# A change to a kernel

A Trainium2 kernel in raw Bass for eight cores. Each change is traced through the code before it is run; then its result is given, and at the end why.

## The inputs

From the reference program:

~~~python
D_MODEL = 2048
BATCH = 2
SEQ = 4096
DEPTH = 4
PLE_DIM = 256
ATTN_WIDTH = D_MODEL // 2
POOL_WIDTH = D_MODEL - ATTN_WIDTH
HEAD_DIM = 64
N_HEADS = ATTN_WIDTH // HEAD_DIM
N_KV_HEADS = max(1, N_HEADS // 8)
KV_GROUP = N_HEADS // N_KV_HEADS
WINDOW = 128
BLOCK = WINDOW
POOL_WINDOWS = (2, 4, 8, 16)
N_POOL_GROUPS = len(POOL_WINDOWS)
POOL_GROUP_DIM = POOL_WIDTH // N_POOL_GROUPS
REL_BUCKETS = 32
REL_MAX_DIST = 128
LN_EPS = 1e-5
DEEPNORM_ALPHA = (2.0 * DEPTH) ** 0.25
DEEPNORM_BETA = (8.0 * DEPTH) ** -0.25
Q_COLS = N_HEADS * HEAD_DIM
KV_COLS = N_KV_HEADS * HEAD_DIM
SPLIT_SIZES = (Q_COLS, KV_COLS, KV_COLS, ATTN_WIDTH, POOL_WIDTH, POOL_WIDTH)
SPLIT_POINTS = tuple(int(c) for c in np.cumsum(SPLIT_SIZES)[:-1])
IN_COLS = int(sum(SPLIT_SIZES))
def setup_inputs(seed: int = 0) -> dict:
    key = jax.random.key(seed)
    ks = jax.random.split(key, 14)
    f32 = jnp.float32
    x = jax.random.normal(ks[0], (BATCH, SEQ, D_MODEL), f32)
    p = jax.random.normal(ks[1], (DEPTH, BATCH, SEQ, PLE_DIM), f32)
    w_in = jax.random.normal(ks[2], (DEPTH, D_MODEL, IN_COLS), f32) * D_MODEL ** -0.5
    b_in = jax.random.normal(ks[3], (DEPTH, IN_COLS), f32) * 0.02
    w_out = jax.random.normal(ks[4], (DEPTH, D_MODEL, D_MODEL), f32) * (D_MODEL ** -0.5 * DEEPNORM_BETA)
    attn_sinks = jax.random.normal(ks[5], (DEPTH, N_HEADS), f32) * 0.5
    rel_bias = jax.random.normal(ks[6], (REL_BUCKETS, N_HEADS), f32) * 0.1
    w_pool = jax.random.normal(ks[7], (DEPTH, N_POOL_GROUPS, POOL_GROUP_DIM, POOL_GROUP_DIM), f32) * POOL_GROUP_DIM ** -0.5
    pool_scale = 1.0 + 0.1 * jax.random.normal(ks[8], (DEPTH, POOL_WIDTH), f32)
    w_ple = jax.random.normal(ks[9], (DEPTH, PLE_DIM, D_MODEL), f32) * PLE_DIM ** -0.5
    w_gate_ple = jax.random.normal(ks[10], (DEPTH, D_MODEL, D_MODEL), f32) * D_MODEL ** -0.5
    ln_gain = 1.0 + 0.02 * jax.random.normal(ks[11], (DEPTH, D_MODEL), f32)
    ln_bias = 0.02 * jax.random.normal(ks[12], (DEPTH, D_MODEL), f32)
    return {"x": x, "p": p, "w_in": w_in, "b_in": b_in, "w_out": w_out,
            "attn_sinks": attn_sinks, "rel_bias": rel_bias, "w_pool": w_pool,
            "pool_scale": pool_scale, "w_ple": w_ple, "w_gate_ple": w_gate_ple,
            "ln_gain": ln_gain, "ln_bias": ln_bias}
~~~

## The kernel

This version passes the check below. Parts that the changes do not touch are left out, as marked.

~~~python
import math
from contextlib import ExitStack
import numpy as np
import concourse.bass as bass
import concourse.mybir as mybir
from concourse.bass_utils import run_bass_kernel_spmd
F32 = mybir.dt.float32
BF16 = mybir.dt.bfloat16
U8 = mybir.dt.uint8
I32 = mybir.dt.int32
AF = mybir.ActivationFunctionType
ALU = mybir.AluOpType
AX = mybir.AxisListType
ESZ = {F32: 4, BF16: 2, U8: 1, I32: 4}
D = 2048
DC = 16
DEPTH = 4
B, S = 2, 4096
NCORES = 8
CHUNK = 1024
HALO = 512
T = CHUNK + HALO
NBLK = T // 128
KEEP = (NBLK - 1) * 128
ALPHA = (2.0 * DEPTH) ** 0.25
LN_EPS = 1e-5
SPLIT = 7
POOL_WINDOWS = (2, 4, 8, 16)
BIG = 1e30
NA = 34
CHUNK_AT = {"k": 0, "v": 1, "q": 2, "ga": 10, "u": 18, "gp": 26}
C_Q, C_K, C_GA, C_U, C_GP, C_PS, C_GAIN, C_BIAS, NCOL = 0, 8, 9, 17, 25, 33, 41, 57, 73
NSLOT = 5
ARENA_BYTES = 211456
class Arena:
    def __init__(self, tensor, size):
        self.t = tensor
        self.size = size
        self.top = 0
    def alloc(self, nbytes):
        off = (self.top + 31) // 32 * 32
        self.top = off + nbytes
        assert self.top <= self.size, ("SBUF arena overflow", self.top, self.size)
        return off
    def view(self, off, shape, dtype):
        n = int(np.prod(shape)) * ESZ[dtype]
        v = self.t[:, off:off + n].bitcast(dtype)
        if len(shape) == 1:
            return v
        names = "abcde"[:len(shape)]
        pat = "p (" + " ".join(names) + ") -> p " + " ".join(names)
        kw = {names[i]: shape[i] for i in range(len(shape) - 1)}
        return v.rearrange(pat, **kw)
    def new(self, shape, dtype):
        n = int(np.prod(shape)) * ESZ[dtype]
        off = self.alloc(n)
        return self.view(off, shape, dtype)
class Signal:
    def __init__(self, nc, stack, name, keys):
        self.sem = stack.enter_context(nc.semaphore(name))
        self.at = {k: i + 1 for i, k in enumerate(keys)}
        self.n = 0
    def __getitem__(self, key):
        return self.sem, self.at[key]
    def up(self, key):
        self.n += 1
        assert self.at[key] == self.n, key
        return self.sem, 1
class Landing:
    def __init__(self, nc, stack, name):
        self.sem = stack.enter_context(nc.semaphore(name))
        self.n = 0
    def up(self):
        self.n += 1
        return self.sem, 16
    def nth(self, n):
        return self.sem, 16 * n
class Slot:
    def __init__(self, kind, idx):
        self.kind, self.idx = kind, idx
        self.map = []
        self.score, self.turn, self.value = [], [], []
class Pass:
    def __init__(self, l, half):
        self.l, self.half = l, half
        self.b0, self.b1 = (l + 1, SPLIT) if half == "A" else (SPLIT, NBLK)
        self.nb = self.b1 - self.b0
        self.N = 128 * self.nb
        self.hal = 128 if half == "A" else 0
        self.wide = self.hal + self.N
        self.x0 = 128 * (self.b0 - 1)
        self.key0 = 0 if half == "A" else 1
# ... lines 93 to 120 left out
def pool_steps(p):
    return [2 + 2 * (pg + 2) + (2 if p.half == "A" else 0) - (0 if p.half == "A" else 1) for pg in range(4)]
def splits(n):
    return [(a, min(a + 512, n)) for a in range(0, n, 512)]
def build_program(n_layers):
    L = n_layers
    assert L == DEPTH
    nc = bass.Bass("TRN2", target_bir_lowering=False)
    def dram(name, shape, kind="ExternalInput"):
        return nc.dram_tensor(name, list(shape), F32, kind=kind).ap()
# ... lines 131 to 139 left out
    vbias_d = dram("vbias", [128, L * 128])
    bias_d = dram("bias", [128, 16 * 256])
    mask_d = dram("mask", [128, 256])
    flag_d = dram("flag", [128, 8])
# ... lines 144 to 146 left out
    stack = ExitStack()
    arena_t = stack.enter_context(nc.sbuf_tensor("arena", [128, ARENA_BYTES], U8))
    psum_t = stack.enter_context(nc.psum_tensor("psum", [128, 8, 512], F32))
    A = Arena(arena_t, ARENA_BYTES)
    x_off = A.alloc(DC * KEEP * 4)
    X = A.view(x_off, [DC, KEEP], F32)
    rxh = A.alloc(24576)
    rab = A.alloc(24576)
    ET = A.new([16, 256], BF16)
    KT = A.new([7 * 128], BF16)
    VT = A.new([7, 128], BF16)
    WS = A.new([NSLOT, 2048], BF16)
    Q_off = A.alloc(2 * 1280)
    SC = A.new([2, 2, 257], F32)
    PR = A.new([2, 2, 256], BF16)
    PTT = A.new([2, 2, 256], BF16)
    gt_off = A.alloc(5 * 2560)
    u_off = A.alloc(2624)
    t_off = A.alloc(2 * 1344)
    pt_off = A.alloc(2560)
    WE = A.new([2, 256], BF16)
    WP = A.new([512], BF16)
    COLS = A.new([L, NCOL], F32)
    HALF = A.new([L, 24], F32)
    SINK = A.new([L, 8, 2], F32)
    VB = A.new([L, 128], F32)
    FLAG = A.new([8], F32)
    NEGF = A.new([1], F32)
    INVC = A.new([4, 16], F32)
    IDF = A.new([128], F32)
    IDENT = A.new([128], BF16)
    ONEF = A.new([128], F32)
    ONE = A.new([2], BF16)
    NEGM = A.new([2, 2], F32)
    SUM = A.new([2, 2], F32)
    REC = A.new([2, 2], F32)
    UC = A.new([8, 16], F32)
    ST = A.new([16], F32)
    VAR, TMP, RS, MR = (A.new([8], F32) for _ in range(4))
    def ring(s):
        return psum_t[:, 2 * s:2 * s + 2, :].rearrange("p a b -> p (a b)")
    score_bank = psum_t[:, 4:6, :]
    spare_bank = psum_t[:, 4:6, :].rearrange("p a b -> p (a b)")
    turn_bank = psum_t[:, 6, 0:256].bitcast(BF16).rearrange("p (a b) -> p a b", a=2)
    stat_bank = psum_t[:, 6, :]
    value_bank = psum_t[:, 7, :]
    passes = [Pass(l, h) for l in range(L) for h in "AB"]
    first, final = passes[0], passes[-1]
    no = {p: i for i, p in enumerate(passes)}
    def prev(p):
        return passes[no[p] - 1] if no[p] else None
    def xh(p, dc, a, b):
        if p is first:
            return A.view(x_off, [DC, KEEP * 2], BF16)[:, dc, KEEP * 2 - p.wide + a:KEEP * 2 - p.wide + b]
        return A.view(rxh, [DC, p.wide], BF16)[:, dc, a:b]
    def ab(p, j):
        return A.view(rab, [DC, p.N], BF16)[:, j, :]
    def big_tile(p, k):
        if p is first:
            return A.view(gt_off + k * 3072 if k < 4 else rxh, [768], F32)
        return A.view(gt_off + k * 2560, [p.N], F32)
    def gate_a(p, j):
        return big_tile(p, j % 2)
    def th_tile(p):
        return big_tile(p, 2)
    def gate_p(p, jb):
        return big_tile(p, 3 + jb % 2)
    def q_tile(p, j):
        if p is first:
            return A.view(rxh + 3072 + (j % 2) * 1536, [768], BF16)
        return A.view(Q_off + (j % 2) * 1280, [p.N], BF16)
    def u_tile(p):
        return A.view(rxh + 6144 if p is first else u_off, [16 + p.N], F32)
    def t_tile(p, k):
        if p is first:
            return A.view(rxh + 9312 + k * 1600, [400], F32)
        return A.view(t_off + k * 1344, [336], F32)
    def p_tile(p):
        return A.view(rxh + 12544 if p is first else pt_off, [2, p.N], BF16)
    def y_tile(p, k, dch):
        return A.view(gt_off + (k * 3072 if p is first else k * 2560), [2, p.N], BF16)[:, dch % 2, :]
    def diag_tile(q, k):
        return A.view(gt_off + 5120 + k * q.N * 4, [q.N], F32)
    def r_tile(q):
        return A.view(rab + 20480, [q.N], F32)
    def mr_tile(q):
        return A.view(gt_off + 5120, [q.N], F32)
    def diff_tile(p, j):
        return ab(p, 8 + (j + 2 if j < 6 else j))
    def edge_table(p):
        return A.view(rxh + 20480 if p is first else rab + 23552, [2, 256], BF16)
    def xrow(p, d):
        return X[:, d, p.x0:p.x0 + p.N]
# ... lines 240 to 254 left out
    through_no = {k: n for n, k in enumerate(through)}
    def bank(key):
        return ring(through_no[key] % 2) if key in through_no else spare_bank
    def sig(name, keys):
        return Signal(nc, stack, name, list(keys))
# ... lines 260 to 268 left out
    def normed_at(d):
        return [] if d < 2 else [2 * d - 4, 2 * d - 3] if d < 4 else [d]
    chunk_mm = sig("chunk_mm", chunks)
    ple_mm = sig("ple_mm", rows)
    map_mm = sig("map_mm", [(p, jb) for p in passes for jb in range(8)])
    score_mm = sig("score_mm", of_subs)
    turn_mm = sig("turn_mm", of_subs)
    value_mm = sig("value_mm", of_subs)
    stat_mm = sig("stat_mm", rows)
    spread_mm = sig("spread_mm", [(p, k) for p in passes for k in ("r", "mr")])
    k_out = sig("k_out", passes)
    q_out = sig("q_out", [(p, j) for p in passes for j in range(8)])
    u_out = sig("u_out", u_order)
    th_out = sig("th_out", th_users)
    gate_in = sig("gate_in", [k for k in th_users if k[1] != "g"])
    prob_exp = sig("prob_exp", two_heads)
    turn_out = sig("turn_out", of_subs)
    y_hi = sig("y_hi", rows)
    y_sq = sig("y_sq", rows)
    spread_out = sig("spread_out", [(p, k) for p in passes for k in ("r", "mr")])
    ln_out = sig("ln_out", rows)
    init = sig("init", ["one", "onef", "ident", "half0", "half1", "half2", "sink", "negf"])
    table = sig("table", ["et"])
    v_out = sig("v_out", passes)
    carry = sig("carry", [(p, w) for p in passes if p.half == "A" for w in "kv"])
    ple_sum = sig("ple_sum", rows)
    th_done = sig("th_done", th_users)
    pool_step = sig("pool_step", [(p, j, k) for p, j in u_order for k in range(pool_steps(p)[j // 2])])
    b_out = sig("b_out", [(p, jb) for p in passes for jb in range(8)])
# ... lines 298 to 301 left out
    a_out = sig("a_out", of_subs)
# ... lines 303 to 309 left out
    xh_in = {(p, k): Landing(nc, stack, "in_xh%d_%d" % (no[p], k)) for p in passes[:2] for k in range(8)}
    x_in = {(p, k): Landing(nc, stack, "in_x%d_%d" % (no[p], k)) for p in passes[:2] for k in range(4)}
    w_in = [Landing(nc, stack, "in_w%d" % k) for k in range(NSLOT)]
    we_in = [Landing(nc, stack, "in_we%d" % k) for k in range(2)]
    wp_in = Landing(nc, stack, "in_wp")
    pt_in = Landing(nc, stack, "in_pt")
    out_done = Landing(nc, stack, "out")
    NCONST = 6
    def last_sub(p):
        return p, len(p.subs) - 1
    def sub_before(p, n, k=1):
        i = sub_no[p, n] - k
        return of_subs[i] if i >= 0 else None
    def pe_program(pe):
        def free_bank(key):
            n = through_no[key]
            if n < 2:
                return
            p, kind, idx = through[n - 2]
            if kind == "k":
                pe.wait_ge(*k_out[p])
            elif kind == "v":
                pe.wait_ge(*v_out[p])
            elif kind == "q":
                pe.wait_ge(*q_out[p, idx])
            elif kind == "u":
                pe.wait_ge(*u_out[p, idx])
# ... lines 337 to 342 left out
            elif kind == "map":
                pe.wait_ge(*b_out[p, idx])
            elif kind == "o":
                pe.wait_ge(*y_out[p, idx])
            else:
                pe.wait_ge(*spread_out[p, kind])
        def weights(key):
            n = chunk_no[key]
            pe.wait_ge(*w_in[n % NSLOT].nth(n // NSLOT + 1))
            return WS[:, n % NSLOT, :].rearrange("p (a b) -> p a b", a=DC)
        def wide_chunk(p, key, a, b):
            free_bank(key)
            W = weights(key)
            out = bank(key)
            if key[1] == "k" and no[p] >= 2:
                pe.wait_ge(*xh_out[p, DC - 1])
            for dc in range(DC):
                if key[1] == "k" and no[p] < 2 and dc % 2 == 0:
                    pe.wait_ge(*xh_in[p, dc // 2].nth(1))
                for c, d in splits(b - a):
                    mm = pe.matmul(out[:, c:d], lhsT=W[:, dc, :], rhs=xh(p, dc, a + c, a + d), start=(dc == 0), stop=(dc == DC - 1))
            mm.then_inc(*chunk_mm.up(key))
        def v_chunk(p):
            key = (p, "v", 0)
            free_bank(key)
            W = weights(key)
            out = bank(key)
            for i in range(p.wide // 128):
                for dc in range(DC):
                    mm = pe.matmul(out[:, i * 128:(i + 1) * 128], lhsT=xh(p, dc, i * 128, (i + 1) * 128), rhs=W[:, dc, :],
                                   start=(dc == 0), stop=(dc == DC - 1))
            mm.then_inc(*chunk_mm.up(key))
        def out_chunk(p, d):
            key = (p, "o", d)
            free_bank(key)
            W = weights(key)
            out = bank(key)
            order = [8, 9, 10, 11, 12, 13, 0, 1, 2, 3, 4, 5, 6, 14, 15, 7]
            for k, c in enumerate(order):
                if d == 0:
                    if k == 0:
                        pe.wait_ge(*b_out[p, 5])
                    if c == 14:
                        pe.wait_ge(*b_out[p, 7])
                    if c == 0:
                        pe.wait_ge(*a_out[p, 7 * p.nb - 1])
                    if c == 7:
                        for n in p.late:
                            values(p, n)
                        pe.wait_ge(*a_out[last_sub(p)])
                for a, b in splits(p.N):
                    mm = pe.matmul(out[:, a:b], lhsT=W[:, c, :], rhs=ab(p, c)[:, a:b], start=(k == 0), stop=(k == DC - 1))
            mm.then_inc(*chunk_mm.up(key))
        def ple(p, d):
            key = (p, "e", d)
            if d == 0:
                pe.wait_ge(*pt_in.nth(no[p] + 1))
            n = DC * no[p] + d
            pe.wait_ge(*we_in[n % 2].nth(n // 2 + 1))
            free_bank(key)
            W = WE[:, n % 2, :].rearrange("p (a b) -> p a b", a=2)
            for kc in range(2):
                for a, b in splits(p.N):
                    mm = pe.matmul(bank(key)[:, a:b], lhsT=W[:, kc, :], rhs=p_tile(p)[:, kc, a:b], start=(kc == 0), stop=(kc == 1))
            mm.then_inc(*ple_mm.up((p, d)))
        def pool_map(p, jb):
            pg = jb // 2
            W = WP.rearrange("p (a b) -> p a b", a=2)
            key = (p, "map", jb)
            pe.wait_ge(*wp_in.nth(4 * no[p] + pg + 1))
            pe.wait_ge(*pool_step[p, 2 * pg + 1, pool_steps(p)[pg] - 1])
            if key in through_no:
# ... lines 415 to 417 left out
            for kc in range(2):
                for a, b in splits(p.N):
                    mm = pe.matmul(bank(key)[:, a:b], lhsT=W[:, kc, (jb % 2) * 128:(jb % 2 + 1) * 128], rhs=diff_tile(p, 2 * pg + kc)[:, a:b],
                                   start=(kc == 0), stop=(kc == 1))
            mm.then_inc(*map_mm.up((p, jb)))
        def scores(p, n):
            j, i = p.subs[n]
            if n == 0:
                pe.wait_ge(*k_out[p])
                if p.half == "B":
                    pe.wait_ge(*carry[prev(p), "k"])
            pe.wait_ge(*q_out[p, j])
            if sub_before(p, n) is not None:
                pe.wait_ge(*score_in[sub_before(p, n) + (1,)])
            if n == 0 and no[p]:
                pe.wait_ge(*b_out[prev(p), 7])
            for hd in range(2):
                half = slice(64 * hd, 64 * hd + 64)
                mm = pe.matmul(score_bank[:, hd, 0:256], lhsT=q_tile(p, j)[half, i * 128:(i + 1) * 128],
                               rhs=KT[half, i * 128:(i + 2) * 128], start=True, stop=True)
            mm.then_inc(*score_mm.up((p, n)))
        def turns(p, n):
            P = PR[:, sub_no[p, n] % 2]
            pe.wait_ge(*prob_out[p, n, 1])
            if sub_before(p, n) is not None:
                pe.wait_ge(*turn_out[sub_before(p, n)])
            if n == 0 and no[p]:
                pe.wait_ge(*stat_step[prev(p), 0])
            for hd in range(2):
                for kc in range(2):
                    cols = slice(kc * 128, (kc + 1) * 128)
                    mm = pe.transpose(out=turn_bank[:, hd, cols], in_=P[:, hd, cols], identity=IDENT)
            mm.then_inc(*turn_mm.up((p, n)))
        def values(p, n):
            j, i = p.subs[n]
            PT = PTT[:, sub_no[p, n] % 2]
            if n == 0:
                pe.wait_ge(*v_out[p])
                if p.half == "B":
                    pe.wait_ge(*carry[prev(p), "v"])
            pe.wait_ge(*turn_out[p, n])
            if sub_before(p, n) is not None:
                pe.wait_ge(*a_out[sub_before(p, n)])
            for kc in range(2):
                for hd in range(2):
                    half = slice(64 * hd, 64 * hd + 64)
                    mm = pe.matmul(value_bank[half, 0:128], lhsT=VT[:, i + kc, half], rhs=PT[:, hd, kc * 128:(kc + 1) * 128],
                                   start=(kc == 0), stop=(kc == 1))
            mm.then_inc(*value_mm.up((p, n)))
        def stats(p, d):
            pe.wait_ge(*y_sq[p, d])
            if d == 0:
                pe.wait_ge(*turn_out[last_sub(p)])
            for k in range(2):
                for i in range(p.nb):
                    mm = pe.matmul(stat_bank[:, k * p.nb + i:k * p.nb + i + 1], lhsT=y_tile(p, k, d)[:, i * 128:(i + 1) * 128],
                                   rhs=ONE[:, 0:1], start=(d == 0 and k == 0 and i == 0), stop=(d == DC - 1), skip_group_check=True)
            mm.then_inc(*stat_mm.up((p, d)))
        def spread(q, k):
            key = (q, ("r", "mr")[k], 0)
            free_bank(key)
            pe.wait_ge(*stat_step[q, 14 + k])
            for a, b in splits(q.N):
                mm = pe.matmul(bank(key)[:, a:b], lhsT=ONEF, rhs=diag_tile(q, k)[:, a:b], start=True, stop=True)
            mm.then_inc(*spread_mm.up(key[:2]))
        pe.wait_ge(*init["ident"])
        for p in passes:
            q = prev(p)
# ... lines 486 to 515 left out
    def act_program(act):
        def col(p, k):
            return COLS[:, p.l, k:k + 1]
        def gate(p, kind, idx):
            key = (p, kind, idx)
            n = th_no[key]
            tile = gate_a(p, idx) if kind == "ga" else gate_p(p, idx)
            act.wait_ge(*chunk_mm[key])
            if idx > 1:
                act.wait_ge(*(a_out[p, (idx - 1) * p.nb - 1] if kind == "ga" else b_out[p, idx - 2]))
            act.activation(out=tile, in_=bank(key)[:, 0:p.N], func=AF.Identity,
                           bias=col(p, (C_GA if kind == "ga" else C_GP) + idx)).then_inc(*gate_in.up(key))
            if n:
                act.wait_ge(*th_done[th_users[n - 1]])
            act.wait_ge(*gate_in[key])
            act.activation(out=th_tile(p), in_=tile, func=AF.Tanh, scale=0.5).then_inc(*th_out.up(key))
        def tanh(p, d):
            key = (p, "g", d)
            act.wait_ge(*chunk_mm[key])
            act.wait_ge(*th_done[th_users[th_no[key] - 1]])
            act.activation(out=th_tile(p), in_=bank(key)[:, 0:p.N], func=AF.Tanh, scale=0.5).then_inc(*th_out.up(key))
        def spread(q, k):
            name = ("r", "mr")[k]
            act.wait_ge(*spread_mm[q, name])
            act.activation(out=r_tile(q) if k == 0 else mr_tile(q), in_=bank((q, name, 0))[:, 0:q.N],
                           func=AF.Copy).then_inc(*spread_out.up((q, name)))
        def ln_final(q, d):
            act.wait_ge(*ln_sub[q, d])
            act.activation(out=xrow(q, d), in_=xrow(q, d), func=AF.Identity, bias=col(q, C_BIAS + d),
                           scale=col(q, C_GAIN + d)).then_inc(*ln_out.up((q, d)))
        act.wait_ge(*const_in.nth(NCONST))
        act.wait_ge(*init["half2"])
        for p in passes:
            q = prev(p)
            for s in p.slots:
                key = (p, s.kind, s.idx)
                if s.kind == "k":
                    act.wait_ge(*chunk_mm[key])
                    if p.half == "B":
                        act.wait_ge(*carry[q, "k"])
                    elif q is not None:
                        act.wait_ge(*score_mm[last_sub(q)])
                    act.activation(out=KT[:, p.key0 * 128:p.key0 * 128 + p.wide], in_=bank(key)[:, 0:p.wide], func=AF.Identity,
                                   bias=col(p, C_K)).then_inc(*k_out.up(p))
                elif s.kind == "q":
                    act.wait_ge(*chunk_mm[key])
                    if s.idx > 1:
                        act.wait_ge(*score_mm[p, (s.idx - 1) * p.nb - 1])
                    act.activation(out=q_tile(p, s.idx), in_=bank(key)[:, 0:p.N], func=AF.Identity,
                                   bias=col(p, C_Q + s.idx)).then_inc(*q_out.up((p, s.idx)))
                elif s.kind == "u":
                    act.wait_ge(*chunk_mm[key])
# ... lines 568 to 570 left out
                    act.activation(out=u_tile(p)[:, h:], in_=bank(key)[:, 0:16 - h + p.N], func=AF.Identity,
                                   bias=col(p, C_U + s.idx)).then_inc(*u_out.up((p, s.idx)))
                elif s.kind == "g":
                    tanh(p, s.idx)
                elif s.kind in ("ga", "gp"):
                    gate(p, s.kind, s.idx)
                for n in s.turn:
                    act.wait_ge(*turn_mm[p, n])
                    if sub_before(p, n, 2) is not None:
                        act.wait_ge(*value_mm[sub_before(p, n, 2)])
                    act.activation(out=PTT[:, sub_no[p, n] % 2], in_=turn_bank, func=AF.Copy).then_inc(*turn_out.up((p, n)))
                for n in s.score:
                    k = sub_no[p, n] % 2
                    act.wait_ge(*score_in[p, n, 1])
                    for hd in range(2):
                        act.activation(out=SC[:, k, hd, :], in_=SC[:, k, hd, :], func=AF.Exp, bias=NEGM[:, k, hd:hd + 1], scale=-1.0,
                                       accum_out=SUM[:, k, hd:hd + 1]).then_inc(*prob_exp.up((p, n, hd)))
            for d in range(DC):
                if q is not None:
# ... lines 590 to 592 left out
                if d > 1:
                    act.wait_ge(*stat_mm[p, d - 2])
                act.activation(out=y_tile(p, 0, d), in_=xrow(p, d), func=AF.Copy).then_inc(*y_hi.up((p, d)))
                act.activation(out=y_tile(p, 1, d), in_=xrow(p, d), func=AF.Square).then_inc(*y_sq.up((p, d)))
                if d < 2 and q is not None:
                    spread(q, d)
# ... lines 599 to 602 left out
    def dve_program(dve):
        def gate(p, kind, idx):
            key = (p, kind, idx)
            tile = gate_a(p, idx) if kind == "ga" else gate_p(p, idx)
            dve.wait_ge(*th_out[key])
            dve.scalar_tensor_tensor(out=tile, in0=th_tile(p), scalar=1.0, in1=tile, op0=ALU.add, op1=ALU.mult).then_inc(*th_done.up(key))
        def residual(p, d):
            th = th_tile(p)
# ... lines 611 to 614 left out
            if no[p] < 2 and d % 4 == 0:
                dve.wait_ge(*x_in[p, d // 4].nth(1))
            if no[p] >= 2:
                dve.wait_ge(*ln_out[passes[no[p] - 2], d])
# ... lines 619 to 621 left out
        def pool_mix(p, jb):
            key = (p, "map", jb)
            dve.wait_ge(*th_done[p, "gp", jb])
            dve.wait_ge(*map_mm[p, max(jb, 7) if jb >= 6 else jb])
            dve.scalar_tensor_tensor(out=ab(p, 8 + jb), in0=bank(key)[:, 0:p.N], scalar=HALF[:, p.l, 16 + jb:17 + jb],
                                     in1=gate_p(p, jb), op0=ALU.mult, op1=ALU.mult).then_inc(*b_out.up((p, jb)))
        def pooling(p, j, h):
            pg = j // 2
# ... lines 630 to 632 left out
            H = p.N // 2
            def up():
                pooled.append(len(pooled))
                return pool_step.up((p, j, pooled[-1]))
            def done():
                return pool_step[p, j, pooled[-1]]
# ... lines 639 to 650 left out
            for k in range(pg + 1):
                n = H + w - 2 ** (k + 1)
                off = 2 ** k
                dst = t_tile(p, k % 2)
                dve.tensor_tensor(out=dst[:, 0:n], in0=src[:, off:off + n], in1=src[:, 0:n], op=ALU.add).then_inc(*up())
                dve.wait_ge(*done())
                src = dst
# ... lines 658 to 666 left out
        def score_sum(p, n):
# ... lines 668 to 670 left out
            if (p, n) in edges:
                table_ = edge_table(p)
                dve.wait_ge(*score_in[sub_before(p, n) + (1,)])
                dve.tensor_scalar(out=table_[:, :, 0:128], in0=pair[:, :, 0:128], scalar1=NEGF[:, 0:1], scalar2=None,
                                  op0=ALU.add).then_inc(*edge_in.up((p, n, 0)))
                dve.tensor_copy(out=table_[:, :, 128:256], in_=pair[:, :, 128:256]).then_inc(*edge_in.up((p, n, 1)))
                dve.wait_ge(*edge_in[p, n, 1])
                pair = table_
            if sub_before(p, n, 2) is not None:
                dve.wait_ge(*prob_out[sub_before(p, n, 2) + (1,)])
            dve.tensor_copy(out=SC[:, k, :, 256], in_=SINK[:, p.l, j, :]).then_inc(*score_in.up((p, n, "sink")))
            dve.wait_ge(*score_mm[p, n])
            for hd in range(2):
                dve.tensor_tensor_reduce(out=SC[:, k, hd, 0:256], in0=score_bank[:, hd, 0:256], in1=pair[:, hd, :], scale=-0.125,
                                         scalar=SINK[:, p.l, j, hd:hd + 1], op0=ALU.add, op1=ALU.min,
                                         accum_out=NEGM[:, k, hd:hd + 1]).then_inc(*score_in.up((p, n, hd)))
        def score_norm(p, n):
            k = sub_no[p, n] % 2
            dve.wait_ge(*prob_exp[p, n, 1])
            dve.reciprocal(out=REC[:, k, :], in_=SUM[:, k, :]).then_inc(*prob_rec.up((p, n)))
            dve.wait_ge(*prob_rec[p, n])
            if sub_before(p, n, 2) is not None:
                dve.wait_ge(*turn_mm[sub_before(p, n, 2)])
            for hd in range(2):
                dve.tensor_scalar(out=PR[:, k, hd, :], in0=SC[:, k, hd, 0:256], scalar1=REC[:, k, hd:hd + 1], scalar2=None,
                                  op0=ALU.mult).then_inc(*prob_out.up((p, n, hd)))
        def attended(p, n):
            j, i = p.subs[n]
            cols = slice(i * 128, (i + 1) * 128)
            dve.wait_ge(*value_mm[p, n])
            dve.wait_ge(*th_done[p, "ga", j])
            dve.scalar_tensor_tensor(out=ab(p, j)[:, cols], in0=value_bank[:, 0:128], scalar=0.5, in1=gate_a(p, j)[:, cols],
                                     op0=ALU.mult, op1=ALU.mult).then_inc(*a_out.up((p, n)))
        def statistics(q):
            nb = q.nb
            def up(k):
                return stat_step.up((q, k))
            def need(k):
                dve.wait_ge(*stat_step[q, k])
            mean, var, r, tmp, mr = ST[:, 0:nb], VAR[:, 0:nb], RS[:, 0:nb], TMP[:, 0:nb], MR[:, 0:nb]
            dve.wait_ge(*stat_mm[q, DC - 1])
            dve.tensor_scalar(out=ST[:, 0:2 * nb], in0=stat_bank[:, 0:2 * nb], scalar1=1.0 / D, scalar2=None, op0=ALU.mult).then_inc(*up(0))
            need(0)
            dve.tensor_tensor(out=tmp, in0=mean, in1=mean, op=ALU.mult).then_inc(*up(1))
            need(1)
            dve.scalar_tensor_tensor(out=var, in0=ST[:, nb:2 * nb], scalar=4.0 * LN_EPS, in1=tmp, op0=ALU.add, op1=ALU.subtract).then_inc(*up(2))
            need(2)
            dve.tensor_scalar(out=r.bitcast(I32), in0=var.bitcast(I32), scalar1=-0.5, scalar2=float(0x5f3759df), op0=ALU.mult,
                              op1=ALU.add).then_inc(*up(3))
            for k in range(3):
                need(3 + 3 * k)
# ... lines 722 to 724 left out
                need(5 + 3 * k)
                dve.scalar_tensor_tensor(out=r, in0=tmp, scalar=1.5, in1=r, op0=ALU.add, op1=ALU.mult).then_inc(*up(6 + 3 * k))
            need(12)
            dve.tensor_tensor(out=mr, in0=mean, in1=r, op=ALU.mult).then_inc(*up(13))
        def diagonals(q):
            nb = q.nb
            dve.wait_ge(*stat_step[q, 13])
            for k, v in enumerate((RS[:, 0:nb], MR[:, 0:nb])):
                dve.tensor_tensor(out=diag_tile(q, k).rearrange("p (a b) -> p a b", b=128), in0=IDF.unsqueeze(1).broadcast_to([128, nb, 128]),
                                  in1=v.unsqueeze(2).broadcast_to([128, nb, 128]), op=ALU.mult).then_inc(*stat_step.up((q, 14 + k)))
        def normalise(q, ds):
            for d in ds:
                dve.wait_ge(*spread_out[q, "r"])
                dve.tensor_tensor(out=xrow(q, d), in0=xrow(q, d), in1=r_tile(q), op=ALU.mult).then_inc(*ln_mul.up((q, d)))
            for d in ds:
                dve.wait_ge(*spread_out[q, "mr"])
                dve.wait_ge(*ln_mul[q, d])
                dve.tensor_tensor(out=xrow(q, d), in0=xrow(q, d), in1=mr_tile(q), op=ALU.subtract).then_inc(*ln_sub.up((q, d)))
        dve.memset(ONE, 1.0).then_inc(*init.up("one"))
        dve.memset(ONEF, 1.0).then_inc(*init.up("onef"))
        dve.wait_ge(*const_in.nth(NCONST))
        dve.tensor_copy(out=IDENT, in_=IDF).then_inc(*init.up("ident"))
        for k, c in enumerate((C_GA, C_GP, C_PS)):
            dve.tensor_scalar(out=HALF[:, :, 8 * k:8 * k + 8], in0=COLS[:, :, c:c + 8], scalar1=0.5, scalar2=None,
                              op0=ALU.mult).then_inc(*init.up("half%d" % k))
        dve.tensor_scalar(out=SINK, in0=SINK, scalar1=-1.0, scalar2=None, op0=ALU.mult).then_inc(*init.up("sink"))
        dve.tensor_scalar(out=NEGF, in0=FLAG[:, 0:1], scalar1=-1.0, scalar2=BIG, op0=ALU.add, op1=ALU.mult).then_inc(*init.up("negf"))
        dve.wait_ge(*init["negf"])
        pooled = []
        for p in passes:
            q = prev(p)
            scored, half_done = [], None
            for s in p.slots:
                for n in scored:
# ... lines 759 to 762 left out
                if s.kind == "v":
                    if q is not None:
                        statistics(q)
                    dve.wait_ge(*chunk_mm[p, "v", 0])
                    if q is not None:
                        dve.wait_ge(*value_mm[last_sub(q)])
                    nv = p.wide // 128
                    dve.tensor_tensor(out=VT[:, p.key0:p.key0 + nv, :], in0=bank((p, "v", 0))[:, 0:p.wide].rearrange("p (a b) -> p a b", a=nv),
                                      in1=VB[:, p.l, :].unsqueeze(1).broadcast_to([128, nv, 128]), op=ALU.add).then_inc(*v_out.up(p))
                elif s.kind == "ga":
                    gate(p, "ga", s.idx)
                elif s.kind == "gp":
                    gate(p, "gp", s.idx)
                elif s.kind == "g":
                    residual(p, s.idx)
                if p is first and s.kind == "q" and s.idx == 0:
                    dve.wait_ge(*table_in.nth(2))
                    dve.scalar_tensor_tensor(out=ET, in0=ET, scalar=8.0, in1=PR[:, 0, 0, :].unsqueeze(1).broadcast_to([128, 16, 256]), op0=ALU.mult,
                                             op1=ALU.add).then_inc(*table.up("et"))
                    dve.wait_ge(*table["et"])
                for jb in s.map:
# ... lines 784 to 794 left out
            if q is not None:
                dve.wait_ge(*b_out[p, 7])
                dve.wait_ge(*th_done[p, "g", DC - 1])
                diagonals(q)
            if p.half == "A":
                dve.wait_ge(*score_mm[last_sub(p)])
                dve.tensor_copy(out=KT[:, 0:128], in_=KT[:, p.N:p.N + 128]).then_inc(*carry.up((p, "k")))
                dve.wait_ge(*value_mm[last_sub(p)])
                dve.tensor_copy(out=VT[:, 0, :], in_=VT[:, p.nb, :]).then_inc(*carry.up((p, "v")))
            nx = passes[no[p] + 1] if 1 <= no[p] < len(passes) - 1 else None
            def next_copy(k):
                a = nx.x0 - nx.hal
                dve.wait_ge(*ln_out[q, k])
                dve.tensor_copy(out=xh(nx, k, 0, nx.wide), in_=X[:, k, a:a + nx.wide]).then_inc(*xh_out.up((nx, k)))
            for d in range(DC):
                if q is not None:
# ... lines 811 to 818 left out
                dve.scalar_tensor_tensor(out=xrow(p, d), in0=bank((p, "o", d))[:, 0:p.N], scalar=2.0, in1=xrow(p, d), op0=ALU.mult,
                                         op1=ALU.add).then_inc(*y_out.up((p, d)))
        statistics(final)
        diagonals(final)
        for d in range(0, DC, 2):
            normalise(final, [d, d + 1])
    def pool_program(pool):
        def load(key):
            p, kind, idx = key
            n = chunk_no[key]
            if n >= NSLOT:
                pool.wait_ge(*chunk_mm[chunks[n - NSLOT]])
            src = wG_d[p.l, idx] if kind == "g" else wO_d[p.l, idx] if kind == "o" else wA_d[p.l, CHUNK_AT[kind] + idx]
            pool.dma_start(out=WS[:, n % NSLOT, :], in_=src).then_inc(*w_in[n % NSLOT].up())
        def x_copy(p, k):
            for_two = xT_d[2 * k:2 * k + 2, :, (p.b0 * 128 - p.hal):p.b1 * 128].rearrange("a p t -> p a t")
            if p is first:
                dst = A.view(x_off, [DC, KEEP * 2], BF16)[:, 2 * k:2 * k + 2, KEEP * 2 - p.wide:]
            else:
                dst = A.view(rxh, [DC, p.wide], BF16)[:, 2 * k:2 * k + 2, :]
            pool.dma_start(out=dst, in_=for_two).then_inc(*xh_in[p, k].up())
        for p in passes:
            for s in p.slots:
# ... lines 842 to 851 left out
                if s.kind == "gp" and s.idx % 2 == 1:
                    n = 4 * no[p] + s.idx // 2
                    if n:
                        pool.wait_ge(*map_mm[passes[(n - 1) // 4], 2 * ((n - 1) % 4) + 1])
                    pool.dma_start(out=WP, in_=wP_d[p.l, s.idx // 2]).then_inc(*wp_in.up())
                load(key)
# ... lines 858 to 863 left out
            for d in range(DC):
                load((p, "o", d))
                if p is first and d == 4:
                    pool.wait_ge(*ple_mm[p, DC - 1])
                    pool.wait_ge(*b_out[p, 7])
                    pool.wait_ge(*score_mm[last_sub(p)])
                if p is first and 4 <= d < 12:
                    x_copy(passes[1], d - 4)
    def sp_program(sp):
        for dst, src in ((COLS.rearrange("p a b -> p (a b)"), cols_d), (SINK.rearrange("p a b c -> p (a b c)"), sink_d),
                         (VB.rearrange("p a b -> p (a b)"), vbias_d), (FLAG, flag_d),
                         (INVC.rearrange("p a b -> p (a b)"), invc_d), (IDF, ident_d)):
            sp.dma_start(out=dst, in_=src).then_inc(*const_in.up())
        for p in passes[:2]:
            for k in range(4):
                if k:
                    sp.wait_ge(*chunk_mm[p, "g", 4 * k - 4])
                elif p is first:
                    sp.wait_ge(*chunk_mm[p, "k", 0])
                else:
                    sp.wait_ge(*chunk_mm[first, "g", DC - 1])
                sp.dma_start(out=X[:, 4 * k:4 * k + 4, p.x0:p.x0 + p.N],
                             in_=xT_d[4 * k:4 * k + 4, :, p.b0 * 128:p.b1 * 128].rearrange("a p t -> p a t")).then_inc(*x_in[p, k].up())
        for p in passes[-2:]:
            for d in range(DC):
                sp.wait_ge(*ln_out[p, d])
                sp.dma_start(out=out_d[d][:, p.b0 * 128 - HALO:p.b1 * 128 - HALO], in_=xrow(p, d)).then_inc(*out_done.up())
        sp.wait_ge(*out_done.nth(2 * DC))
    block = stack.enter_context(nc.Block())
    block.tensor(pe_program)
# ... lines 894 to 900 left out
def _t5_bucket(dist):
    max_exact = 16
    d = np.maximum(dist, 0)
    d_f = np.maximum(d, 1).astype(np.float64)
    large = max_exact + (np.log(d_f / max_exact) / math.log(128 / max_exact) * (32 - max_exact)).astype(np.int64)
    large = np.minimum(large, 31)
    return np.where(d < max_exact, d, large)
# ... lines 908 to 920 left out
def _pair_cols(j):
    return np.concatenate([64 * j + np.arange(64), 512 + 64 * j + np.arange(64)])
# ... lines 923 to 925 left out
    def chunk(cols):
        w = w_in[:, cols]
        return w.reshape(DC, 128, 128).transpose(1, 0, 2).reshape(128, 2048)
# ... lines 929 to 934 left out
    for kind, lists in where.items():
# ... lines 936 to 949 left out
    def ochunks(w, kc):
        r = w.reshape(kc, 128, DC, 128).transpose(2, 1, 0, 3)
        return np.ascontiguousarray(r).reshape(DC, 128, kc * 128)
# ... lines 953 to 957 left out
    sink = np.stack([sk[0:8], sk[8:16]], axis=1).reshape(16)
    return wA, wP, wG, wO, wE, cols, sink, b_in[1152:1280]
_PROG_CACHE = {}
def _get_prog(n_layers):
    if n_layers not in _PROG_CACHE:
        _PROG_CACHE[n_layers] = build_program(n_layers)
    return _PROG_CACHE[n_layers]
def _run_layers(x_full, inp, layers):
# ... lines 966 to 970 left out
    bias = np.ascontiguousarray(gathered[:, :, heads].transpose(0, 2, 1)).reshape(128, 16 * 256)
# ... lines 972 to 978 left out
    sink = np.tile(np.concatenate([w[6] for w in lw])[None], (128, 1)).astype(np.float32)
    vbias = np.tile(np.concatenate([w[7] for w in lw])[None], (128, 1)).astype(np.float32)
    p_all = np.asarray(inp["p"], np.float32)
    in_maps = []
    for c in range(NCORES):
# ... lines 984 to 994 left out
        first = ch == 0
        in_maps.append({
# ... lines 997 to 1000 left out
            "invc": np.tile((inv_head if first else inv_std).reshape(1, 64), (128, 1)).astype(np.float32),
# ... lines 1002 to 1010 left out
def kernel(**inputs):
    x = np.asarray(inputs["x"], np.float32)
    return _run_layers(x, inputs, list(range(DEPTH)))
~~~

## The check

Each version is built for the chip and then run in the instruction-level simulator with its race detector on. The run must end, and the outputs must be finite and agree with the reference within bounds. A version can fail by a data race, a semaphore race, a deadlock, NaN or inf, wrong values, a read of memory that it has not written, or a refusal by the build. The simulator fills memory that was never written with NaN and refuses most reads of bytes that still belong to an earlier tile.

## Change 1, to the kernel above

~~~diff
--- before.py
+++ after.py
@@ -153,14 +153,14 @@
     rxh = A.alloc(24576)
     rab = A.alloc(24576)
     ET = A.new([16, 256], BF16)
-    KT = A.new([7 * 128], BF16)
-    VT = A.new([7, 128], BF16)
+    KT = A.new([2, 7 * 128], BF16)
+    VT = A.new([7, 2, 128], BF16)
     WS = A.new([NSLOT, 2048], BF16)
     Q_off = A.alloc(2 * 1280)
     SC = A.new([2, 2, 257], F32)
     PR = A.new([2, 2, 256], BF16)
     PTT = A.new([2, 2, 256], BF16)
-    gt_off = A.alloc(5 * 2560)
+    gt_off = A.alloc(4 * 2560)
     u_off = A.alloc(2624)
     t_off = A.alloc(2 * 1344)
     pt_off = A.alloc(2560)
@@ -169,7 +169,7 @@
     COLS = A.new([L, NCOL], F32)
     HALF = A.new([L, 24], F32)
     SINK = A.new([L, 8, 2], F32)
-    VB = A.new([L, 128], F32)
+    VB = A.new([2, 128], F32)
     FLAG = A.new([8], F32)
     NEGF = A.new([1], F32)
     INVC = A.new([4, 16], F32)
@@ -185,7 +185,7 @@
     VAR, TMP, RS, MR = (A.new([8], F32) for _ in range(4))
     def ring(s):
         return psum_t[:, 2 * s:2 * s + 2, :].rearrange("p a b -> p (a b)")
-    score_bank = psum_t[:, 4:6, :]
+    score_bank = psum_t[:, 4, :]
     spare_bank = psum_t[:, 4:6, :].rearrange("p a b -> p (a b)")
     turn_bank = psum_t[:, 6, 0:256].bitcast(BF16).rearrange("p (a b) -> p a b", a=2)
     stat_bank = psum_t[:, 6, :]
@@ -203,14 +203,14 @@
         return A.view(rab, [DC, p.N], BF16)[:, j, :]
     def big_tile(p, k):
         if p is first:
-            return A.view(gt_off + k * 3072 if k < 4 else rxh, [768], F32)
+            return A.view(gt_off + k * 3072 if k < 3 else rxh, [768], F32)
         return A.view(gt_off + k * 2560, [p.N], F32)
     def gate_a(p, j):
         return big_tile(p, j % 2)
     def th_tile(p):
         return big_tile(p, 2)
     def gate_p(p, jb):
-        return big_tile(p, 3 + jb % 2)
+        return big_tile(p, 3 if jb < 7 else 0)
     def q_tile(p, j):
         if p is first:
             return A.view(rxh + 3072 + (j % 2) * 1536, [768], BF16)
@@ -226,7 +226,9 @@
     def y_tile(p, k, dch):
         return A.view(gt_off + (k * 3072 if p is first else k * 2560), [2, p.N], BF16)[:, dch % 2, :]
     def diag_tile(q, k):
-        return A.view(gt_off + 5120 + k * q.N * 4, [q.N], F32)
+        if k and q is first:
+            return A.view(rxh + 20480, [q.N], F32)
+        return A.view(gt_off + 5120 + k * 2560, [q.N], F32)
     def r_tile(q):
         return A.view(rab + 20480, [q.N], F32)
     def mr_tile(q):
@@ -276,7 +278,7 @@
     value_mm = sig("value_mm", of_subs)
     stat_mm = sig("stat_mm", rows)
     spread_mm = sig("spread_mm", [(p, k) for p in passes for k in ("r", "mr")])
-    k_out = sig("k_out", passes)
+    k_out = sig("k_out", [(p, hd) for p in passes for hd in range(2)])
     q_out = sig("q_out", [(p, j) for p in passes for j in range(8)])
     u_out = sig("u_out", u_order)
     th_out = sig("th_out", th_users)
@@ -287,7 +289,7 @@
     y_sq = sig("y_sq", rows)
     spread_out = sig("spread_out", [(p, k) for p in passes for k in ("r", "mr")])
     ln_out = sig("ln_out", rows)
-    init = sig("init", ["one", "onef", "ident", "half0", "half1", "half2", "sink", "negf"])
+    init = sig("init", ["one", "onef", "ident", "half0", "half1", "half2", "sink", "negf", "zerok", "zero"])
     table = sig("table", ["et"])
     v_out = sig("v_out", passes)
     carry = sig("carry", [(p, w) for p in passes if p.half == "A" for w in "kv"])
@@ -313,6 +315,7 @@
     we_in = [Landing(nc, stack, "in_we%d" % k) for k in range(2)]
     wp_in = Landing(nc, stack, "in_wp")
     pt_in = Landing(nc, stack, "in_pt")
+    vb_in = [Landing(nc, stack, "in_vb%d" % l) for l in range(L)]
     out_done = Landing(nc, stack, "out")
     NCONST = 6
     def last_sub(p):
@@ -327,7 +330,7 @@
                 return
             p, kind, idx = through[n - 2]
             if kind == "k":
-                pe.wait_ge(*k_out[p])
+                pe.wait_ge(*k_out[p, 1])
             elif kind == "v":
                 pe.wait_ge(*v_out[p])
             elif kind == "q":
@@ -423,7 +426,7 @@
         def scores(p, n):
             j, i = p.subs[n]
             if n == 0:
-                pe.wait_ge(*k_out[p])
+                pe.wait_ge(*k_out[p, 1])
                 if p.half == "B":
                     pe.wait_ge(*carry[prev(p), "k"])
             pe.wait_ge(*q_out[p, j])
@@ -431,11 +434,8 @@
                 pe.wait_ge(*score_in[sub_before(p, n) + (1,)])
             if n == 0 and no[p]:
                 pe.wait_ge(*b_out[prev(p), 7])
-            for hd in range(2):
-                half = slice(64 * hd, 64 * hd + 64)
-                mm = pe.matmul(score_bank[:, hd, 0:256], lhsT=q_tile(p, j)[half, i * 128:(i + 1) * 128],
-                               rhs=KT[half, i * 128:(i + 2) * 128], start=True, stop=True)
-            mm.then_inc(*score_mm.up((p, n)))
+            pe.matmul(score_bank, lhsT=q_tile(p, j)[:, i * 128:(i + 1) * 128], rhs=KT[:, :, i * 128:(i + 2) * 128], start=True,
+                      stop=True).then_inc(*score_mm.up((p, n)))
         def turns(p, n):
             P = PR[:, sub_no[p, n] % 2]
             pe.wait_ge(*prob_out[p, n, 1])
@@ -460,9 +460,8 @@
                 pe.wait_ge(*a_out[sub_before(p, n)])
             for kc in range(2):
                 for hd in range(2):
-                    half = slice(64 * hd, 64 * hd + 64)
-                    mm = pe.matmul(value_bank[half, 0:128], lhsT=VT[:, i + kc, half], rhs=PT[:, hd, kc * 128:(kc + 1) * 128],
-                                   start=(kc == 0), stop=(kc == 1))
+                    mm = pe.matmul(value_bank[:, 0:128], lhsT=VT[:, i + kc, hd, :], rhs=PT[:, hd, kc * 128:(kc + 1) * 128],
+                                   start=(kc == 0 and hd == 0), stop=(kc == 1 and hd == 1))
             mm.then_inc(*value_mm.up((p, n)))
         def stats(p, d):
             pe.wait_ge(*y_sq[p, d])
@@ -521,8 +520,12 @@
             n = th_no[key]
             tile = gate_a(p, idx) if kind == "ga" else gate_p(p, idx)
             act.wait_ge(*chunk_mm[key])
-            if idx > 1:
-                act.wait_ge(*(a_out[p, (idx - 1) * p.nb - 1] if kind == "ga" else b_out[p, idx - 2]))
+            if kind == "ga" and idx > 1:
+                act.wait_ge(*a_out[p, (idx - 1) * p.nb - 1])
+            if kind == "gp" and 0 < idx < 7:
+                act.wait_ge(*b_out[p, idx - 1])
+            if kind == "gp" and idx == 7:
+                act.wait_ge(*a_out[p, 7 * p.nb - 1])
             act.activation(out=tile, in_=bank(key)[:, 0:p.N], func=AF.Identity,
                            bias=col(p, (C_GA if kind == "ga" else C_GP) + idx)).then_inc(*gate_in.up(key))
             if n:
@@ -555,8 +558,12 @@
                         act.wait_ge(*carry[q, "k"])
                     elif q is not None:
                         act.wait_ge(*score_mm[last_sub(q)])
-                    act.activation(out=KT[:, p.key0 * 128:p.key0 * 128 + p.wide], in_=bank(key)[:, 0:p.wide], func=AF.Identity,
-                                   bias=col(p, C_K)).then_inc(*k_out.up(p))
+                    elif no[p] == 0:
+                        act.wait_ge(*init["zero"])
+                    for hd in range(2):
+                        half = slice(64 * hd, 64 * hd + 64)
+                        act.activation(out=KT[half, hd, p.key0 * 128:p.key0 * 128 + p.wide], in_=bank(key)[half, 0:p.wide], func=AF.Identity,
+                                       bias=COLS[half, p.l, C_K:C_K + 1]).then_inc(*k_out.up((p, hd)))
                 elif s.kind == "q":
                     act.wait_ge(*chunk_mm[key])
                     if s.idx > 1:
@@ -681,7 +688,7 @@
             dve.tensor_copy(out=SC[:, k, :, 256], in_=SINK[:, p.l, j, :]).then_inc(*score_in.up((p, n, "sink")))
             dve.wait_ge(*score_mm[p, n])
             for hd in range(2):
-                dve.tensor_tensor_reduce(out=SC[:, k, hd, 0:256], in0=score_bank[:, hd, 0:256], in1=pair[:, hd, :], scale=-0.125,
+                dve.tensor_tensor_reduce(out=SC[:, k, hd, 0:256], in0=score_bank[:, hd * 256:hd * 256 + 256], in1=pair[:, hd, :], scale=-0.125,
                                          scalar=SINK[:, p.l, j, hd:hd + 1], op0=ALU.add, op1=ALU.min,
                                          accum_out=NEGM[:, k, hd:hd + 1]).then_inc(*score_in.up((p, n, hd)))
         def score_norm(p, n):
@@ -749,7 +756,9 @@
                               op0=ALU.mult).then_inc(*init.up("half%d" % k))
         dve.tensor_scalar(out=SINK, in0=SINK, scalar1=-1.0, scalar2=None, op0=ALU.mult).then_inc(*init.up("sink"))
         dve.tensor_scalar(out=NEGF, in0=FLAG[:, 0:1], scalar1=-1.0, scalar2=BIG, op0=ALU.add, op1=ALU.mult).then_inc(*init.up("negf"))
-        dve.wait_ge(*init["negf"])
+        dve.memset(KT.rearrange("p a b -> p (a b)"), 0.0).then_inc(*init.up("zerok"))
+        dve.memset(VT.rearrange("p a b c -> p (a b c)"), 0.0).then_inc(*init.up("zero"))
+        dve.wait_ge(*init["zero"])
         pooled = []
         for p in passes:
             q = prev(p)
@@ -767,8 +776,12 @@
                     if q is not None:
                         dve.wait_ge(*value_mm[last_sub(q)])
                     nv = p.wide // 128
-                    dve.tensor_tensor(out=VT[:, p.key0:p.key0 + nv, :], in0=bank((p, "v", 0))[:, 0:p.wide].rearrange("p (a b) -> p a b", a=nv),
-                                      in1=VB[:, p.l, :].unsqueeze(1).broadcast_to([128, nv, 128]), op=ALU.add).then_inc(*v_out.up(p))
+                    if p.l >= 2 and p.half == "A":
+                        dve.wait_ge(*vb_in[p.l].nth(1))
+                    halves = VT.rearrange("p n a (b c) -> p n (a b) c", b=2)[:, p.key0:p.key0 + nv, 0:4:3, :]
+                    dve.tensor_tensor(out=halves, in0=bank((p, "v", 0))[:, 0:p.wide].rearrange("p (n a c) -> p n a c", n=nv, a=2),
+                                      in1=VB[:, p.l % 2, :].rearrange("p (a c) -> p a c", a=2).unsqueeze(1).broadcast_to([128, nv, 2, 64]),
+                                      op=ALU.add).then_inc(*v_out.up(p))
                 elif s.kind == "ga":
                     gate(p, "ga", s.idx)
                 elif s.kind == "gp":
@@ -798,9 +811,9 @@
                 diagonals(q)
             if p.half == "A":
                 dve.wait_ge(*score_mm[last_sub(p)])
-                dve.tensor_copy(out=KT[:, 0:128], in_=KT[:, p.N:p.N + 128]).then_inc(*carry.up((p, "k")))
+                dve.tensor_copy(out=KT[:, :, 0:128], in_=KT[:, :, p.N:p.N + 128]).then_inc(*carry.up((p, "k")))
                 dve.wait_ge(*value_mm[last_sub(p)])
-                dve.tensor_copy(out=VT[:, 0, :], in_=VT[:, p.nb, :]).then_inc(*carry.up((p, "v")))
+                dve.tensor_copy(out=VT[:, 0, :, :], in_=VT[:, p.nb, :, :]).then_inc(*carry.up((p, "v")))
             nx = passes[no[p] + 1] if 1 <= no[p] < len(passes) - 1 else None
             def next_copy(k):
                 a = nx.x0 - nx.hal
@@ -871,7 +884,7 @@
                     x_copy(passes[1], d - 4)
     def sp_program(sp):
         for dst, src in ((COLS.rearrange("p a b -> p (a b)"), cols_d), (SINK.rearrange("p a b c -> p (a b c)"), sink_d),
-                         (VB.rearrange("p a b -> p (a b)"), vbias_d), (FLAG, flag_d),
+                         (VB.rearrange("p a b -> p (a b)"), vbias_d[:, 0:256]), (FLAG, flag_d),
                          (INVC.rearrange("p a b -> p (a b)"), invc_d), (IDF, ident_d)):
             sp.dma_start(out=dst, in_=src).then_inc(*const_in.up())
         for p in passes[:2]:
@@ -884,6 +897,9 @@
                     sp.wait_ge(*chunk_mm[first, "g", DC - 1])
                 sp.dma_start(out=X[:, 4 * k:4 * k + 4, p.x0:p.x0 + p.N],
                              in_=xT_d[4 * k:4 * k + 4, :, p.b0 * 128:p.b1 * 128].rearrange("a p t -> p a t")).then_inc(*x_in[p, k].up())
+        for l in range(2, L):
+            sp.wait_ge(*v_out[passes[2 * l - 3]])
+            sp.dma_start(out=VB[:, l % 2, :], in_=vbias_d[:, l * 128:(l + 1) * 128]).then_inc(*vb_in[l].up())
         for p in passes[-2:]:
             for d in range(DC):
                 sp.wait_ge(*ln_out[p, d])
~~~

### Trace

1. The diff, hunk by hunk.
 - Arena: KT becomes [2, 896], VT [7, 2, 128], `gt_off` five tiles to four, VB four layers to two.
 - PSUM: `score_bank` shrinks from banks 4 and 5 to bank 4.
 - Tiles: the first pass's `big_tile` uses rxh for k = 3; `gate_p` is tile 3 for jb < 7 and tile 0 for jb = 7; `diag_tile(first, 1)` moves to rxh+20480.
 - Signals: `k_out` has two keys per pass, `init` gains "zerok" and "zero", `vb_in` is new.
 - PE: k waits use `k_out[p, 1]`; scores become one matmul, values four full-width matmuls.
 - ACT: gate waits change; K is written in two halves.
 - DVE: score reads are sliced flat, two memsets are added, the V write is block-diagonal, and carries cover both halves.
 - SP: VB starts with 256 columns, with two later reloads.

2. Space. KT 1792→3584 is +1792, VT +1792, gt 12800→10240 is −2560, and VB 2048→1024 is −1024. The sum is 0 and every size is a multiple of 32, so the arena top is unchanged.

3. Tile extents. First pass: tiles 0..2 end at 3·3072 = 9216 ≤ 10240; tile 3 is rxh 0..3072, and `q_tile` starts at rxh+3072. Later passes: N = 640, four tiles of 2560 fill 10240 exactly. `y_tile` ends at 6144 in the first pass and at 5120 later. `diag_tile` k=0 for first spans 5120..8192; for later passes the two spans are 5120..7680 and 7680..10240. Nothing printed passes the end of gt.

4. Does `diag_tile(first, 1)`, rxh 20480..23552, hit live data? It is written in pass 1 by `diagonals(first)`. Pass 1 has hal 0, so its xh takes 16·640·2 = 20480 bytes and ends exactly there. The first pass's `edge_table` is finished, since its reads are DVE's own and come before the `stat_step[q, 13]` that `diagonals(q)` waits for. Pass 2's xh is 16·768·2 = 24576 bytes, and chunk 13 begins at 19968, so it overlaps. `next_copy(13)` executes `dve.wait_ge(*ln_out[q, k])`; that follows `ln_sub`, which follows `spread_out[q, "mr"]`, which follows `spread_mm`, the PE read of this tile. The chain closes it.

5. Diagonal and mr tiles against gates. `diagonals(q)` waits for `b_out[p, 7]` and `th_done[p, "g", DC - 1]`, so tiles 2 and 3 are free. `mr_tile(first)` spans 5120..8192 and touches tile 3 from 7680. Its reader is `normalise`; ACT's `ln_final` waits `ln_sub[q, d]`, which precedes ACT's pass 2 gate if it is called there in the tail (those calls are partly left out). `gate_p(0)` of a later pass also overwrites the previous diagonal k=1, which ACT's `spread` has already waited for through `spread_mm`.

6. Gate reuse. Tile 3 is used by gp 0..6, and `if kind == "gp" and 0 < idx < 7` waits `b_out[p, idx - 1]`: gp 1 waits mix 0, gp 6 waits mix 5, each being that tile's last reader. gp 7 takes tile 0, last held by ga 6; subs come nb per j, and `a_out[p, 7 * p.nb - 1]` is the last read of j = 6. Next in tile 0 is `y_tile(p, 0, 0)`; `out_chunk` waits `b_out[p, 7]` before its c == 14 matmul, so y_out, and hence y, comes after that read. There is no overwrite race.

7. Can these stronger waits form a cycle? DVE's `gate(gp, idx)` waits `th_out`, whose ACT instruction now waits `b_out[idx - 1]`. That mix must stand earlier in DVE's order than gate idx; previously only mix idx−2 had to. For gp 7, the j = 6 turns on ACT and attends on DVE must stand before it. The slot lists are built in `Pass.__init__`, left out. Printed evidence: mix 6 waits map 7 (`max(jb, 7) if jb >= 6`), and gp 7 avoids waiting on `b_out[6]`, where such a cycle would be expected. `out_chunk` emits `p.late` only after its wait for `a_out[p, 7 * p.nb - 1]`, so every j = 6 value is issued earlier on PE. The order for idx 1..6 cannot be settled from the printed lines. It stays an open risk, not a finding.

8. K. For hd 0, partitions 0..63 of KT[:, 0] hold k and 64..127 stay zero; hd 1 is the mirror. Bank, bias and output slices share the partitions 64hd..64hd+63. The first write waits `init["zero"]`: q is None in the first pass, so the `elif no[p] == 0` branch is reached. Both k_out increments come in ACT order, and waiting for `[p, 1]` covers both. The zeros are never overwritten: carries copy KT[:, :, N:N+128] into block 0, zeros onto zeros. Indices: A for l = 0 writes 7 blocks, B writes blocks 1..5, and scores read i..i+1, at most block 6.

9. Scores. K = 128 partitions, M = 128; the moving operand is [2, 256] with step 896, so N = 512, and the output is 512 fp32 = 2 KiB, exactly bank 4. The Trainium skill's PSUM page limits one matmul to one bank, which holds. Columns 0..255 are head 0 because KT's other half is zero there. DVE reads `hd * 256`. The output is 2-D while rhs is 3-D; element counts match, 512 to 512. How the builder compares ranks is not printed. The next write to bank 4 still waits `score_in[..., 1]`.

10. V. VT viewed as n (a b) c has index 0 = (hd 0, first half) and 3 = (hd 1, second half), which `0:4:3` selects: two entries. Output steps are 256, 192, 1: three free dims, shape [128, nv, 2, 64], matched by in0 and by the broadcast VB. The skill's page on DVE operands gives tensor-tensor three 3-D patterns; its SBUF page counts partitions separately, so this fits. The four value matmuls form one group: start only at kc 0, hd 0 and stop only at kc 1, hd 1. Each head's zero columns add zero to the other head's rows. P is finite and VT was memset, so no NaN arises.

11. Init order. DVE issues negf, zerok, zero, matching keys 8, 9, 10, so `up` asserts hold. `dve.wait_ge(*init["zero"])` orders the VT memset before V writes; PE reads VT after `v_out`, and KT after k_out.

12. VB. The initial DMA brings layers 0 and 1. For l = 2, SP waits `v_out[passes[1]]`, the last reader of slot 0; for l = 3, `passes[3]`, of slot 1. DVE waits `vb_in[l]` ≥ 16 in half A, and half B follows on the same queue. SP reaches this after the pass 1 x loads, which need only pass 1's chunks, and its output DMAs come afterwards, so SP blocks nobody. Each landing semaphore carries one DMA.

13. Weighing. Space, extents, zero padding, accumulation flags and VB reuse all close. The riskiest new access is gp 7 in tile 0, closed against overwriting by `act.wait_ge(*a_out[p, 7 * p.nb - 1])`. The remaining doubt is a deadlock from the tighter gp waits with unseen slot order, then the builder's view of the 3-D moving operand. The forecast is that it passes.

Verdict before the run: it passes the check (chance of passing: 70 in 100).

### Result

The version passed the check. It also gave the right result on a Trainium2 chip.

## Why change 1 passed

A near version failed with a semaphore race:

~~~text
SemaphoreRace: DVE (I-32060) waits for semaphore $172 in_vb >= 16, which can be met by SP (I-37486) (incremented it to 16) and also by SP (I-37488) (incremented it to 32): on hardware the wait may pass after either.
~~~

From that version to this one:

~~~diff
--- before.py
+++ after.py
@@ -316,5 +316,5 @@
     wp_in = Landing(nc, stack, "in_wp")
     pt_in = Landing(nc, stack, "in_pt")
-    vb_in = Landing(nc, stack, "in_vb")
+    vb_in = [Landing(nc, stack, "in_vb%d" % l) for l in range(L)]
     out_done = Landing(nc, stack, "out")
     NCONST = 6
@@ -778,5 +778,5 @@
                     nv = p.wide // 128
                     if p.l >= 2 and p.half == "A":
-                        dve.wait_ge(*vb_in.nth(p.l - 1))
+                        dve.wait_ge(*vb_in[p.l].nth(1))
                     halves = VT.rearrange("p n a (b c) -> p n (a b) c", b=2)[:, p.key0:p.key0 + nv, 0:4:3, :]
                     dve.tensor_tensor(out=halves, in0=bank((p, "v", 0))[:, 0:p.wide].rearrange("p (n a c) -> p n a c", n=nv, a=2),
@@ -900,5 +900,5 @@
         for l in range(2, L):
             sp.wait_ge(*v_out[passes[2 * l - 3]])
-            sp.dma_start(out=VB[:, l % 2, :], in_=vbias_d[:, l * 128:(l + 1) * 128]).then_inc(*vb_in.up())
+            sp.dma_start(out=VB[:, l % 2, :], in_=vbias_d[:, l * 128:(l + 1) * 128]).then_inc(*vb_in[l].up())
         for p in passes[-2:]:
             for d in range(DC):
~~~

The easiest place to break was the two reloads of `VB`. SP issues the layer 2 load after `v_out[passes[1]]` and the layer 3 load after `v_out[passes[3]]`. DVE waits for the layer 2 load in `passes[4]`, after it has already signalled `v_out[passes[3]]`. Nothing makes SP wait for the first landing, so both loads may be in flight when DVE waits.

With one `Landing`, the near version's `vb_in.nth(p.l - 1)` asked for 16 at layer 2. The message shows SP I-37486 reaching 16 and SP I-37488 reaching 32, either able to meet that wait. The rule comes from the message and from the Trainium skill's DMA page: engines finish independently, and two in-flight DMAs sharing a semaphore can fill each other's count, so a wait meant for only one of them needs that one to have its own.

`vb_in = [Landing(nc, stack, "in_vb%d" % l) for l in range(L)]` gives each load its own, and `vb_in[p.l].nth(1)` can then be met only by that load's full 16. Slot reuse is kept safe by the `v_out` waits. The version passed the check and gave the right result on the chip.

The trace in hindsight. Step 12 held the deciding fact, "Each landing semaphore carries one DMA", true of `vb_in`. It did not work out that the two reloads can overlap, and step 13 put the main risk on gp 7 instead.

Step 12 is false in "which need only pass 1's chunks": the first pass 1 load waits `chunk_mm[first, "g", DC - 1]`. Step 3 is false in "Later passes: N = 640": half A of layer 2 has 512 and of layer 3 has 384; the bounds still hold.

Steps 5 and 7 rested partly on left-out lines. The result settles step 7's deadlock doubt and step 9's doubt about the builder accepting the 3-D moving operand.

To carry over. When a change adds several DMA loads on one landing semaphore and the consumer has a wait meant for only an earlier one of them, check whether a later load can be issued before that wait and also before that earlier load has landed; if it can, the wait races, and a semaphore for each load removes the race.
